# A change to a kernel

A Trainium2 kernel in raw Bass. Each change is traced through the code before it is run; then its result is given, and at the end why.

## The inputs

From the reference program:

~~~python
D_MODEL = 1024
BATCH = 1
SEQ = 512
DEPTH = 2
A_HEADS = 8
A_HEAD_DIM = 64
IDX_HEADS = 8
IDX_DIM = 64
TOPK_MAX = 256
B_HEADS = 8
Q_RANK = 256
KV_RANK = 128
NOPE_DIM = 64
ROPE_DIM = 32
V_DIM = 64
ROPE_THETA = 10000.0
NUM_BUCKETS = 32
MAX_DISTANCE = 128
D_FF = 2816
CONV_WIDTH = 3
Q_BLOCK = 128
LN_EPS = 1e-5
RMS_EPS = 1e-6
DEEPNORM_ALPHA = (2 * DEPTH) ** 0.25
DEEPNORM_BETA = (8 * DEPTH) ** -0.25
A_WIDTH = A_HEADS * A_HEAD_DIM
B_WIDTH = B_HEADS * V_DIM
SPLIT_SIZES = (A_WIDTH, A_WIDTH, A_WIDTH, IDX_HEADS * IDX_DIM, IDX_DIM, IDX_HEADS,
               Q_RANK, KV_RANK, ROPE_DIM, D_MODEL, D_MODEL)
IN_WIDTH = sum(SPLIT_SIZES)
CHUNK = 64
N_A_LAYERS = DEPTH // 2
N_B_LAYERS = DEPTH - N_A_LAYERS
RET_HEADS = 8
RET_QK_DIM = D_MODEL // RET_HEADS
RET_V_DIM = 2 * RET_QK_DIM
RET_QK_WIDTH = RET_HEADS * RET_QK_DIM
RET_WIDTH = RET_HEADS * RET_V_DIM
RET_IN_WIDTH = 2 * RET_QK_WIDTH + 2 * RET_WIDTH
DIFF_HEADS = 8
DIFF_V_DIM = 2 * DIFF_HEAD_DIM
EPS = 1e-6
def setup_inputs(seed=0):
    out = dict(first_inputs(seed))
    for name, value in second_inputs(seed + 1).items():
        if name != "x":
            out[name + "_2"] = value
    return out
def setup_inputs(seed=0):
    import zlib
    import numpy as np
    out = dict(_drawn_inputs(seed))
    spreads = {}
    factors = {'rel_bias': 8.0,
     'b_ada': 4.835,
     'q_norm_g': 8.0,
     'kv_norm_g': 8.0,
     'conv_b': 8.0,
     'kv_norm_2': 3.154,
     'lam_q2_2': 25.488,
     'lam_k2_2': 200.0,
     'sub_norm_b_2': 119.314,
     'lam_k1_2': 4.104}
    for name, (base, spread) in spreads.items():
        noise = np.random.default_rng([zlib.crc32(name.encode()), seed]).standard_normal(out[name].shape)
        drawn = base * np.exp(spread * noise) if base else spread * noise
        out[name] = jnp.asarray(drawn.astype(out[name].dtype))
    for name, factor in factors.items():
        out[name] = (out[name] * factor).astype(out[name].dtype)
    return out
~~~

## The kernel

This version passes the check below. Parts that the changes do not touch are left out, as marked.

~~~python
import math
from contextlib import ExitStack
import numpy as np
import concourse.bass as bass
from concourse import mybir
fp32 = mybir.dt.float32
fp32r = mybir.dt.float32r
bf16 = mybir.dt.bfloat16
i32 = mybir.dt.int32
ALU = mybir.AluOpType
ACT = mybir.ActivationFunctionType
P = 128
D = 1024
S = 512
DEPTH = 2
KD = D // P
NB = S // P
H = 8
HD = 64
# ... lines 20 to 25 left out
ALPHA = (2 * DEPTH) ** 0.25
# ... lines 27 to 29 left out
SLOT = 2048
GSLOT = 11 * P
KB = 1024
SLOT_IDX, SLOT_QK, SLOT_VA, SLOT_GATE, SLOT_UQ, SLOT_UKV, SLOT_BR, SLOT_OUT, SLOT_UP, SLOT_DOWN, SLOTS = (
    0, 4, 8, 10, 18, 19, 20, 24, 28, 50, 66)
TILE_IDX, TILE_QK, TILE_VA, TILE_GATE, TILE_UQ, TILE_UK, TILE_UV, TILE_BR, TILE_OUT, TILE_UP, TILE_DOWN, TILES = (
    0, 8, 16, 20, 36, 44, 48, 52, 68, 76, 120, 128)
HALVES = 9
SLOT2_Q, SLOT2_V, SLOT2_GATE, SLOT2_OUTA, SLOT2_K2, SLOT2_V2, SLOT2_Q2, SLOT2_G2, SLOT2_OUTB, SLOTS2 = (
    0, 8, 16, 24, 32, 36, 40, 44, 48, 52)
TILE2_Q, TILE2_V, TILE2_GATE, TILE2_OUTA, TILE2_K2, TILE2_V2, TILE2_Q2, TILE2_G2, TILE2_OUTB, TILES2 = (
    0, 16, 32, 48, 56, 64, 72, 80, 88, 96)
P_ADA, P_LN1G, P_LN1B, P_LN2G, P_LN2B, P_QN, P_KVN, P_CW, P_CB, P_IW, NP1 = (
    0, 48, 56, 64, 72, 80, 82, 83, 83 + 3 * 44, 83 + 4 * 44, 83 + 4 * 44 + 64)
Q_PRE, Q_POST, Q_KVN, Q_SUB, Q_LAM, NP2 = 0, 16, 32, 40, 41, 41 + 256
C_ID, C_ONE, C_MEAN, C_TRI, C_THR, C_INV, C_SGN, C_LNE, C_RMSE, C_SEL, NC = (
# ... lines 46 to 70 left out
    for at, half in ((D_RC, 64), (D_DC, 32)):
# ... lines 72 to 75 left out
    for at, half in ((D_SW1, 64), (D_SW2, 32)):
# ... lines 77 to 84 left out
def build(nc, a):
    ctx = ExitStack()
    with ctx:
        base = -(-nc.sbuf_base // 64) * 64
        def sb(name, shape, at, dt=fp32):
            return nc.alloc_sbuf_tensor_at(name, shape, dt, offset=base + int(at))
        def sem(name):
            return ctx.enter_context(nc.semaphore(name))
        x = sb("x", [P, KD, S], 0)
        w_raw = [sb(f"w_raw{i}", [P, SLOT], (16 + 8 * i) * KB) for i in range(2)]
        w_hi = [sb(f"w_hi{i}", [P, SLOT], (32 + 8 * i) * KB, fp32r) for i in range(2)]
        w_lo = [sb(f"w_lo{i}", [P, SLOT], (48 + 8 * i) * KB, fp32r) for i in range(2)]
        h_hi = sb("h_hi", [P, KD, S], 64 * KB, fp32r)
        h_lo = sb("h_lo", [P, KD, S], 80 * KB, fp32r)
        at = 96 * KB
        fixed = {}
        def keep(name, cols, dt=fp32):
            nonlocal at
            fixed[name] = sb(name, [P, cols], at, dt)
            at += -(-cols * 4 // 32) * 32
            return fixed[name]
# ... lines 106 to 108 left out
        par = [keep(f"par{i}", NP1) for i in range(DEPTH)]
        assert at - par_at >= 4 * S
        par2 = keep("par2", NP2)
        mod = [keep(f"mod{i}", 48) for i in range(DEPTH)]
        csilu = keep("csilu", 8)
        iw_tok = keep("iw_tok", 32)
        nmax = keep("nmax", 64)
        esum = keep("esum", 64)
# ... lines 117 to 122 stand in the diff
        ln_eps, rms_eps = ck[:, C_LNE:C_LNE + 1], ck[:, C_RMSE:C_RMSE + 1]
        gates = sb("gates", [P, 16, S], 109 * KB)
# ... lines 125 to 146 left out
        m_hi = sb("m_hi", [P, KD, S], 141 * KB, fp32r)
        m_lo = sb("m_lo", [P, KD, S], 157 * KB, fp32r)
# ... lines 149 to 152 left out
        cv = [sb(f"cv{i}", [P, S], 197 * KB + 2 * 2080 + 2048 * i) for i in range(2)]
        ytmp = [sb(f"ytmp{i}", [P, S], (88 + 2 * i) * KB) for i in range(2)]
# ... lines 155 to 160 stand in the diff
        step_m = [sb(f"step_m{i}", [P, S], (175 + i) * KB, bf16) for i in range(8)]
        wb = [sb(f"wb{i}", [P, 4, P], (183 + i) * KB, bf16) for i in range(3)]
# ... lines 163 to 199 left out
        banks = [ctx.enter_context(nc.psum_tensor(f"bank{i}", [P, 512], fp32)) for i in range(8)]
# ... lines 201 to 204 left out
        w_hi_done = sem("w_hi_done")
        w_ready = sem("w_ready")
        tile_done = sem("tile_done")
        tile_evac = sem("tile_evac")
# ... lines 209 to 213 left out
        ada_mod = sem("ada_mod")
# ... lines 215 to 223 left out
        h_hid = sem("h_hid")
        h_ready = sem("h_ready")
# ... lines 226 to 250 left out
        br_hi = sem("br_hi")
# ... lines 252 to 262 stand in the diff
        u_mul = sem("u_mul")
# ... lines 264 to 291 left out
        def tdone(l, t):
            return TILE_PRE + l * TILES + t + 1
        def slot_no(l, m):
            return l * SLOTS + m
        def hidx(l, which):
            return 2 * l + which
# ... lines 298 to 304 left out
        def _(sp):
# ... lines 306 to 326 left out
            def weights_loop(l, m, count, src, at):
                with sp.Fori(0, count // 2) as it:
                    for s in range(2):
                        sp.wait_ge(w_ready, it * 2 + (slot_no(l, m) + s - 1))
                        cols = src.shape[-1]
# ... lines 332 to 339 left out
            for l in range(DEPTH):
# ... lines 341 to 368 left out
                weights_loop(l, SLOT_BR, SLOT_DOWN - SLOT_BR, ws, SLOT_BR - 1)
                for f in range(KD + 1):
# ... lines 371 to 380 stand in the diff
            weights(2, 0, ws[0])
            weights(2, 1, ws[1])
            sp.wait_ge(std_done, 2 * DEPTH)
            sp.dma_start(rope[:, :], tab[:, D_RC:D_DC]).then_inc(tab_loaded, 16)
            sp.dma_start(mean_w, tab[:, D_SW1:D_SW2]).then_inc(tab_loaded, 16)
            sp.wait_ge(x_ready, KD * 2 * DEPTH)
# ... lines 387 to 394 left out
            sp.dma_start(mean_w, tab[:, D_SW2:D_BLK]).then_inc(tab_loaded, 16)
            sp.dma_start(causal, tab[:, D_BLK:D_DEC]).then_inc(tab_loaded, 16)
            weights_loop(2, SLOT2_OUTA, SLOTS2 - SLOT2_OUTA, ws, SLOT2_OUTA)
            for j in range(KD):
                sp.wait_ge(x_ready, (2 * DEPTH + 1) * KD + j + 1)
                sp.dma_start(a["out"][j], x[:, j, :]).then_inc(stored, 16)
# ... lines 401 to 406 stand in the diff
                        r = (first + s) % 2
# ... lines 408 to 424 stand in the diff
                pe.wait_ge(w_ready, slot_no(l, m) + 1)
            def wait_bank(l, t, nbanks=4):
                pe.wait_ge(tile_evac, tdone(l, t - nbanks))
            def mm3(out, w, cols, xh, xl, first, last):
                nc.tensor.matmul(out, w[0][:, cols], xh, start=first, stop=False)
                nc.tensor.matmul(out, w[0][:, cols], xl, start=False, stop=False)
                return nc.tensor.matmul(out, w[1][:, cols], xh, start=False, stop=last)
            def split(l, m):
                r = slot_no(l, m) % 2
                return w_hi[r], w_lo[r]
            def tile(out, w, at, xh, xl, ks, k0=0, first=True, last=True):
                for k in range(ks):
                    ins = mm3(out, w, slice(at + k * P, at + (k + 1) * P), xh[:, k0 + k, :], xl[:, k0 + k, :],
                              first and k == 0, last and k == ks - 1)
                return ins
            def tiles_loop(l, m, t, slots, after_slot=None):
                n = slot_no(l, m)
                with pe.Fori(0, slots // 2) as it:
                    for s in range(2):
                        pe.wait_ge(w_ready, it * 2 + (n + s + 1))
                        for q in range(2):
                            tt = t + 2 * s + q
                            pe.wait_ge(tile_evac, it * 4 + tdone(l, tt - 4))
                            tile(banks[tt % 4][:, :], split(l, m + s), q * D, h_hi, h_lo, KD).then_inc(tile_done, 1)
                        if after_slot:
                            after_slot(it, s)
            def ada_group(first, halves, late):
                pe.wait_ge(ada_used, 2 * (first + halves))
                for j in range(4 * halves):
                    ins = nc.tensor.matmul(banks[6][:, j:j + 1], ada_acc[late][:, j // 4, (j % 4) * P:(j % 4 + 1) * P],
                                           ones[:, 0:1], start=True, stop=True)
                ins.then_inc(ada_sum, 1)
# ... lines 457 to 473 left out
            def attention(l, kind):
# ... lines 475 to 479 left out
                for t in range(NU + 6):
# ... lines 481 to 512 left out
                    if t >= 5 and (t - 5) % H == H - 1:
# ... lines 514 to 519 left out
                                                      ident)
# ... lines 521 to 540 stand in the diff
                                  (h_hi[:, k, m * P:(m + 1) * P], h_lo[:, k, m * P:(m + 1) * P]), slice(0, P),
# ... lines 542 to 558 left out
                for half in range(2):
                    w = split(l, SLOT_VA + half)
                    wait_slot(l, SLOT_VA + half)
                    for m in range(NB):
                        if half == 0:
                            wait_bank(l, TILE_VA + m)
                        for k in range(4):
                            kk = 4 * half + k
                            ins = mm3(banks[m][:, :], (h_hi[:, kk, m * P:(m + 1) * P], h_lo[:, kk, m * P:(m + 1) * P]),
                                      slice(0, P), w[0][:, k * 512:(k + 1) * 512], w[1][:, k * 512:(k + 1) * 512],
                                      kk == 0, kk == KD - 1)
                        if half:
                            ins.then_inc(tile_done, 1)
# ... lines 572 to 585 stand in the diff
                pe.wait_ge(o_evac, NU * (aidx(l, 0) + 1))
                pe.wait_ge(yt_lo, NB * (aidx(l, 0) + 1))
                pe.wait_ge(c_done, 3 * (l + 1))
                w = split(l, SLOT_UQ)
                wait_slot(l, SLOT_UQ)
                for h in range(H):
                    wait_bank(l, TILE_UQ + h)
                    tile(banks[h % 4][:, :], w, h * 2 * P, c_hi, c_lo, 2).then_inc(tile_done, 1)
# ... lines 594 to 606 left out
                with pe.Fori(0, 2) as it:
                    for s in range(2):
                        pe.wait_ge(w_ready, it * 2 + (n + s + 1))
                        for q in range(2):
                            for branch in range(2):
                                b = 2 * q + branch
# ... lines 613 to 659 stand in the diff
                    pe.wait_ge(tile_evac, it * 4 + tdone(l, t + j))
                    pe.wait_ge(qk_ready, it * 4 + (swaps + j + 1))
                    nc.tensor.matmul(banks[4 + j % 2][:, :], matrix,
                                     dst[:, bass.ds(it * 4 + j, 1), :].rearrange("p o s -> p (o s)"),
# ... lines 664 to 820 left out
        def _(act):
# ... lines 822 to 827 left out
            def chain(ins):
                nonlocal n_act
                n_act += 1
                ins.then_inc(act_c, 1)
                act.wait_ge(act_c, n_act)
            def split_hi(l, m, cols=SLOT):
                n = slot_no(l, m)
                act.wait_ge(w_full[n % 2], 16 * (n // 2 + 1))
                A_(w_hi[n % 2][:, 0:cols], w_raw[n % 2][:, 0:cols], ACT.Copy).then_inc(w_hi_done, 1)
# ... lines 837 to 845 left out
            for i in range(NB):
                n = (i + 1) * P
                with act.Fori(0, 4) as it:
                    for half in range(2):
                        act.wait_ge(bias_mm, it * 2 + (i * 8 + half + 3))
                        act.wait_ge(bias_stored[half], it * 16 + 16 * (i * 4 + 1))
                        A_(stage[half][:, 0:n], banks[4 + half][:, 0:n], ACT.Copy).then_inc(bias_out, 1)
                        act.wait_ge(bias_out, it * 2 + (i * 8 + half + 3))
# ... lines 854 to 866 stand in the diff
            def softmax(l, kind):
                Ai = aidx(l, kind)
                for t in range(NU + 7):
# ... lines 870 to 875 left out
                    if 2 <= t <= NU + 1:
# ... lines 877 to 882 left out
                        A_(PT[u % 2][:, 0:n], banks[6 + u % 2][:, 0:n], ACT.Copy).then_inc(pt_evac, 1)
                    if t >= 6 and (t - 6) % H == H - 1:
                        i = (t - 6) // H
# ... lines 886 to 913 stand in the diff
                    if t < 4:
                        evac(l, t, iq[:, t, :]).then_inc(tile_evac, 1)
                    elif t == 4:
                        act.wait_ge(tile_done, tdone(l, t))
                        A_(ik2[0:64, :], banks[0][0:64, :], ACT.Copy)
                        act.wait_ge(kr_ready, l + 1)
                        A_(ik2[64:128, :], banks[0][0:64, :], ACT.Copy).then_inc(tile_evac, 1)
# ... lines 921 to 945 left out
                for t in range(8):
                    out, scale = (qa[:, t, :], HD ** -0.5) if t < 4 else (ka[:, t - 4, :], 1.0)
# ... lines 948 to 980 left out
                for f in range(KD):
                    act.wait_ge(m_ready, l * KD + f + 1)
                    for branch in range(2):
                        evac(l, TILE_BR + 2 * f + branch, br[2 * (f % 2) + branch][:, :]).then_inc(tile_evac, 1)
                    if f % 2:
                        split_hi(l, SLOT_BR + f // 2 + 2)
# ... lines 987 to 1002 stand in the diff
                        j0 = l * KF + s
                        act.wait_ge(conv, it * 8 + (4 * j0 + 4))
                        act.wait_ge(u_ready, it * 2 + (j0 + 1))
                        for c in range(2):
                            act.wait_ge(tile_done, it * 4 + tdone(l, t + c))
# ... lines 1008 to 1010 left out
                            A_(cv[c][:, :], banks[(t + c) % 4][:, :], ACT.Identity, bias=b, scale=w2
                               ).then_inc(tile_evac, 1)
# ... lines 1013 to 1016 left out
                        A_(u_hi[:, bass.ds(it * 2 + s, 1), :].rearrange("p o s -> p (o s)"), cv[0][:, :], ACT.Copy
                           ).then_inc(u_hid, 1)
                for f in range(KD):
# ... lines 1020 to 1034 stand in the diff
                A_(out[:, :], banks[4][:, :], ACT.Sqrt, bias=rms_eps, scale=1.0 / D).then_inc(std_done, 1)
            def take_h(which):
                for j in range(KD):
                    act.wait_ge(h_tmp, KD * which + j + 1)
                    A_(h_hi[:, j, :], ht[j % 2][:, :], ACT.Copy).then_inc(h_hid, 1)
# ... lines 1040 to 1047 left out
            def values_loop(m, t, groups, dst, half):
                with act.Fori(0, groups) as it:
                    act.wait_ge(half_done, it + (DEPTH * HALVES + half + 1))
                    split_hi_loop(it, 2, m + 2)
                    for b in range(NB):
                        act.wait_ge(tile_done, it * 4 + tdone(2, t + b))
                        A_(dst[:, b, bass.ds(it * 512, 512)], banks[b][:, :], ACT.Copy).then_inc(tile_evac, 1)
                    split_hi_loop(it, 2, m + 3)
            def gate_loop(m, t, slots, dst):
                with act.Fori(0, slots // 2) as it:
                    for q in range(4):
                        act.wait_ge(tile_done, it * 4 + tdone(2, t + q))
                        A_(dst[:, bass.ds(it * 4 + q, 1), :].rearrange("p o s -> p (o s)"), banks[q][:, :], ACT.Silu
# ... lines 1061 to 1068 stand in the diff
            act.wait_ge(qk_ready, 2 + 16)
            gate_loop(SLOT2_GATE, TILE2_GATE, 8, gr)
            for U in range(NB * H):
                act.wait_ge(r_var, U + 1)
                A_(bst[:, 32 + U % 2:33 + U % 2], bst[:, 16 + 2 * (U % 2) + 1:18 + 2 * (U % 2)], ACT.Sqrt, bias=rms_eps
# ... lines 1074 to 1079 left out
            A_(y_hi[:, 14:16, 3 * P:], yt[1][:, :, :], ACT.Copy).then_inc(ry_hi, 1)
            k0 = KD * (2 * DEPTH + 1)
            for f in range(KD):
                evac(2, TILE2_OUTA + f, y2[:, f, :], 2).then_inc(tile_evac, 1)
                split_hi(2, SLOT2_OUTA + f + 2)
                act.wait_ge(tile_evac, tdone(2, TILE2_OUTA + f))
# ... lines 1086 to 1092 stand in the diff
            values_loop(SLOT2_V2, TILE2_V2, 2, v2, 4)
            take_h(2)
# ... lines 1095 to 1133 left out
            k0 = KD * (2 * DEPTH + 3)
# ... lines 1135 to 1143 left out
        def _(dve):
# ... lines 1145 to 1150 left out
            def chain(ins):
                nonlocal n_dve
                n_dve += 1
                ins.then_inc(dve_c, 1)
                dve.wait_ge(dve_c, n_dve)
            def f32(ap):
                return ap.bitcast(fp32)
# ... lines 1158 to 1186 left out
            def ada_halves(number, count, late, part):
                with dve.Fori(0, count) as it:
                    acc = ada_acc[late][:, bass.ds(it + part, 1), :].rearrange("p o s -> p (o s)")
                    ring = (ada_early, ada_late)[late]
                    for s in range(2):
                        dve.wait_ge(ada_full[s], it * 16 + 16 * (number + 1))
                        for k in range(4):
                            c = csilu[:, 4 * s + k:4 * s + k + 1]
                            w = ring[s][:, k * 512:(k + 1) * 512]
                            if s == 0 and k == 0:
                                ins = V.tensor_scalar(acc, w, c, None, ALU.mult)
                            else:
                                ins = V.scalar_tensor_tensor(acc, w, c, acc, ALU.mult, ALU.add)
                            if k < 3:
                                ins.then_inc(ada_step, 1)
                                dve.wait_ge(ada_step, it * 6 + (number * 6 + 3 * s + k + 1))
                            else:
                                ins.then_inc(ada_used, 1)
                                dve.wait_ge(ada_used, it * 2 + (number * 2 + s + 1))
            def ada_take(l, group):
                dve.wait_ge(ada_sum, 2 * l + group + 1)
                cols = slice(16, 48) if group else slice(0, 16)
                chain(V.tensor_tensor(mod[l][:, cols], banks[6][:, 0:cols.stop - cols.start], par[l][:, cols], ALU.add))
                first = 32 if group else 8
                V.tensor_scalar(mod[l][:, first:first + 8], mod[l][:, first:first + 8], 1.0, None, ALU.add
                                ).then_inc(ada_mod, 1)
            for i in range(NB):
                n = (i + 1) * P
                with dve.Fori(0, 4) as it:
                    for half in range(2):
                        dve.wait_ge(bias_mm, it * 2 + (i * 8 + half + 1))
                        for g in range(4):
                            V.tensor_scalar(step_m[half * 4 + g][:, 0:n], posf[:, 0:n],
                                            qpos[:, bass.ds(it * 8 + (i * 32 + half * 4 + g), 1)], None, ALU.is_le
                                            ).then_inc(step_ready, 1)
                if i == 0:
                    dve.wait_ge(c_ready, 1)
# ... lines 1224 to 1234 stand in the diff
                U = Ai * NU + t
                n = (i + 1) * P
# ... lines 1237 to 1249 left out
            def softmax(l, kind):
                Ai = aidx(l, kind)
                for t in range(NU + 7):
# ... lines 1253 to 1265 left out
                    if t >= 6 and (t - 6) % H == H - 1:
                        i = (t - 6) // H
                        dve.wait_ge(yt_hi, Ai * NB + i + 1)
                        at = (slice(None), slice(4 * kind, 4 * kind + 4), slice(i * P, (i + 1) * P))
# ... lines 1270 to 1292 stand in the diff
                dve.wait_ge(tile_done, tdone(l, 4))
# ... lines 1294 to 1329 left out
                for i in range(1, NB):
                    n = (i + 1) * P
                    sc = sel[:, sel_at[i]:sel_at[i] + n]
# ... lines 1333 to 1351 left out
                for f in range(KD):
                    p, q = br[2 * (f % 2)], br[2 * (f % 2) + 1]
                    dve.wait_ge(tile_evac, tdone(l, TILE_BR + 2 * f))
                    V.tensor_tensor(p[:, :], p[:, :], gates[:, f, :], ALU.mult)
                    dve.wait_ge(tile_evac, tdone(l, TILE_BR + 2 * f + 1))
                    chain(V.tensor_tensor(q[:, :], q[:, :], gates[:, KD + f, :], ALU.mult))
                    V.tensor_tensor(p[:, :], p[:, :], q[:, :], ALU.add).then_inc(br_sum, 1)
                    dve.wait_ge(br_hi, l * KD + f + 1)
                    dve.wait_ge(br_sum, l * KD + f + 1)
# ... lines 1361 to 1368 stand in the diff
                    for s in range(2):
                        t = TILE_UP + 2 * s
# ... lines 1371 to 1386 left out
                        j = bass.ds(it * 2 + s, 1)
# ... lines 1388 to 1398 stand in the diff
                    dve.wait_ge(std_done, 2 * DEPTH + e + 1)
                    chain(V.reciprocal(rstd[:, :], rstd[:, :]))
                for j in range(KD + 1):
                    if j < KD:
                        dve.wait_ge(h_ready, KD * hidx(2, which) + j - 1)
# ... lines 1404 to 1445 left out
            def ret_gate(U):
                h, i = divmod(U, NB)
                at = (slice(None), slice(2 * h, 2 * h + 2), slice(i * P, (i + 1) * P))
# ... lines 1449 to 1453 left out
            def ret_lo(U):
                h, i = divmod(U, NB)
                at = (slice(None), slice(2 * h, 2 * h + 2), slice(i * P, (i + 1) * P))
# ... lines 1457 to 1575 left out
    stream, par, down, ukv, ada = [], [], [], [], []
# ... lines 1577 to 1579 left out
        at = np.cumsum([0, 512, 512, 512, 512, 64, 8, 256, 128, 32, 1024, 1024])
# ... lines 1581 to 1610 left out
        cols(sub_norm_b_2[0], 1), np.broadcast_to(lam, (P, 256))], axis=1)
    rel = np.asarray(rel_bias)
    before = np.concatenate([np.zeros((1, H), f), rel[:-1]])
# ... lines 1614 to 1633 left out
~~~

## The check

Each version is built for the chip and then run in the instruction-level simulator with its race detector on. The run must end, and the outputs must be finite and agree with the reference within bounds. A version can fail by a data race, a semaphore race, a deadlock, NaN or inf, wrong values, a read of memory that it has not written, or a refusal by the build. The simulator fills memory that was never written with NaN and refuses most reads of bytes that still belong to an earlier tile.

## Change 1, to the kernel above

~~~diff
--- before.py
+++ after.py
@@ -117,6 +117,7 @@
         rsum = keep("rsum", 64)
         top8 = keep("top8", 8)
         small = keep("small", 32)
+        ln_gb = keep("ln_gb", 16)
         assert at <= 109 * KB, at
         ident, ones, mean_w = ck[:, C_ID:C_ID + P], ck[:, C_ONE:C_ONE + P], ck[:, C_MEAN:C_MEAN + P]
         causal = ck[:, C_TRI:C_TRI + 512]
@@ -155,6 +156,10 @@
         ht = [sb(f"ht{i}", [P, S], (187 + 2 * i) * KB) for i in range(2)]
         sq = [sb(f"sq{i}", [P, S], (191 + 2 * i) * KB) for i in range(2)]
         rstd = sb("rstd", [P, S], 195 * KB)
+        ln_sq = [sb(f"ln_sq{i}", [P, S], (197 + 2 * i) * KB) for i in range(2)]
+        ln_shift = sb("ln_shift", [P, S], 201 * KB)
+        ln_rstd = sb("ln_rstd", [P, S], 203 * KB)
+        ln_mean = sb("ln_mean", [P, S], 205 * KB)
         ada_early = [sb(f"ada_early{i}", [P, SLOT], (109 + 8 * i) * KB) for i in range(2)]
         ada_late = [sb(f"ada_late{i}", [P, SLOT], (64 + 8 * i) * KB) for i in range(2)]
         ada_acc = [sb("ada_acc_early", [P, 8, 512], 125 * KB), sb("ada_acc_late", [P, 4, 512], 80 * KB)]
@@ -252,11 +257,17 @@
         m_ready = sem("m_ready")
         z_ready = sem("z_ready")
         mean_done = sem("mean_done")
+        shift_ready = sem("shift_ready")
         zc_ready = sem("zc_ready")
         sq_ready = sem("sq_ready")
         sq_used = sem("sq_used")
+        rest_done = sem("rest_done")
+        rest_ready = sem("rest_ready")
+        var_ready = sem("var_ready")
         std_done = sem("std_done")
+        zs_ready = sem("zs_ready")
         zn_ready = sem("zn_ready")
+        gb_ready = sem("gb_ready")
         x_ready = sem("x_ready")
         conv = sem("conv")
         silu = sem("silu")
@@ -371,10 +382,10 @@
                     if f < KD:
                         for s in range(2):
                             weights(l, SLOT_DOWN + 2 * f + s, a["w_down"][l, 2 * f + s])
-                    if l == 0 and 1 <= f <= 4:
-                        if f == 1:
+                    if l == 0 and f < 4:
+                        if f == 0:
                             sp.wait_ge(tile_done, tdone(0, TILE_DOWN - 1))
-                        for k in range(22 + 2 * f, 24 + 2 * f):
+                        for k in range(24 + 2 * f, 26 + 2 * f):
                             ada(k, ada_late)
             ws = a["w_stream2"]
             tab = a["consts2"]
@@ -401,6 +412,11 @@
             sp.wait_ge(stored, 16 * KD)
         @block.gpsimd
         def _(pool):
+            def lo(n, cols=SLOT):
+                r = n % 2
+                pool.wait_ge(w_hi_done, n + 1)
+                nc.gpsimd.tensor_tensor(w_lo[r][:, 0:cols], w_raw[r][:, 0:cols],
+                                        w_hi[r][:, 0:cols].bitcast(fp32), ALU.subtract).then_inc(w_ready, 1)
             def lo_loop(first, count, cols):
                 with pool.Fori(0, count // 2) as it:
                     for s in range(2):
@@ -408,17 +424,29 @@
                         pool.wait_ge(w_hi_done, it * 2 + (first + s + 1))
                         nc.gpsimd.tensor_tensor(w_lo[r][:, 0:cols], w_raw[r][:, 0:cols],
                                                 w_hi[r][:, 0:cols].bitcast(fp32), ALU.subtract).then_inc(w_ready, 1)
+            def norm_sub(l, which):
+                k = 2 * l + which
+                pool.wait_ge(rest_ready, k + 1)
+                pool.wait_ge(zc_ready, KD * (k + 1))
+                for f in range(2, KD):
+                    nc.gpsimd.tensor_tensor(x[:, f, :], x[:, f, :], ln_mean[:, :], ALU.subtract).then_inc(zs_ready, 1)
+            lo(slot_no(0, 0))
+            lo(slot_no(0, 1))
             for l in range(DEPTH):
                 n = slot_no(l, 0)
-                lo_loop(n, SLOT_UQ, SLOT)
-                for m, cols in ((SLOT_UQ, SLOT), (SLOT_UKV, 1024)):
-                    r = (n + m) % 2
-                    pool.wait_ge(w_hi_done, n + m + 1)
-                    nc.gpsimd.tensor_tensor(w_lo[r][:, 0:cols], w_raw[r][:, 0:cols],
-                                            w_hi[r][:, 0:cols].bitcast(fp32), ALU.subtract).then_inc(w_ready, 1)
-                lo_loop(n + SLOT_BR, SLOT_DOWN - SLOT_BR, SLOT)
+                lo_loop(n + 2, SLOT_UQ - 2, SLOT)
+                lo(n + SLOT_UQ)
+                lo(n + SLOT_UKV, 1024)
+                lo_loop(n + SLOT_BR, SLOT_UP - SLOT_BR, SLOT)
+                lo(n + SLOT_UP)
+                norm_sub(l, 0)
+                lo(n + SLOT_UP + 1)
+                lo_loop(n + SLOT_UP + 2, SLOT_DOWN - SLOT_UP - 2, SLOT)
                 lo_loop(n + SLOT_DOWN, SLOTS - SLOT_DOWN, GSLOT)
-            lo_loop(slot_no(2, 0), SLOTS2, SLOT)
+                lo(n + SLOTS)
+                norm_sub(l, 1)
+                lo(n + SLOTS + 1)
+            lo_loop(slot_no(2, 2), SLOTS2 - 2, SLOT)
         @block.tensor
         def _(pe):
             def wait_slot(l, m):
@@ -521,20 +549,61 @@
                         ins.then_inc(yt_done, 1)
             def stat(w, bank, src, f, first=0):
                 return nc.tensor.matmul(banks[bank][:, :], w, src, start=(f == first), stop=(f == KD - 1))
-            def variance(l, which):
+            def norm_stats(l, which, f):
                 k = 2 * l + which
-                for f in range(KD):
-                    pe.wait_ge(sq_ready, k * KD + f + 1)
-                    stat(mean_w, 5, sq[f % 2][:, :], f).then_inc(sq_used, 1)
+                def first_mean(j):
+                    pe.wait_ge(z_ready, 4 * k + j + 1)
+                    ins = nc.tensor.matmul(banks[4][:, :], mean_w, x[:, j, :], start=(j == 0), stop=(j == 3))
+                    if j == 3:
+                        ins.then_inc(mean_done, 1)
+                def rest(j):
+                    pe.wait_ge(zc_ready, KD * k + j + 1)
+                    ins = nc.tensor.matmul(banks[5][:, :], mean_w, x[:, j, :], start=(j == 4), stop=(j == KD - 1))
+                    if j == KD - 1:
+                        ins.then_inc(rest_done, 1)
+                def square(j):
+                    pe.wait_ge(sq_ready, KD * k + j + 1)
+                    nc.tensor.matmul(banks[7][:, :], mean_w, ln_sq[j % 2][:, :], start=(j == 0), stop=(j == KD - 1)
+                                     ).then_inc(sq_used, 1)
+                if 1 <= f <= 4:
+                    first_mean(f - 1)
+                elif f == 5:
+                    square(0)
+                    square(1)
+                elif f == 6:
+                    square(2)
+                    square(3)
+                    rest(4)
+                    square(4)
+                elif f == 7:
+                    for j in range(5, KD):
+                        rest(j)
+                        square(j)
+            def slot_tiles(l, m, t):
+                wait_slot(l, m)
+                for q in range(2):
+                    wait_bank(l, t + q)
+                    tile(banks[(t + q) % 4][:, :], split(l, m), q * D, h_hi, h_lo, KD).then_inc(tile_done, 1)
+            def first_slot(l, m, t, xh, xl, ready, count, nbanks=4):
+                w = split(l, m)
+                wait_slot(l, m)
+                for q in range(2):
+                    wait_bank(l, t + q, nbanks)
+                for k in range(KD):
+                    pe.wait_ge(ready, count + k + 1)
+                    for q in range(2):
+                        ins = mm3(banks[q][:, :], w, slice(q * D + k * P, q * D + (k + 1) * P), xh[:, k, :], xl[:, k, :],
+                                  k == 0, k == KD - 1)
+                        if k == KD - 1:
+                            ins.then_inc(tile_done, 1)
             def wait_h(l, which):
                 pe.wait_ge(h_ready, KD * (hidx(l, which) + 1))
             for l in range(DEPTH):
-                wait_h(l, 0)
-                tiles_loop(l, SLOT_IDX, TILE_IDX, 4)
+                first_slot(l, SLOT_IDX, TILE_IDX, h_hi, h_lo, h_ready, KD * hidx(l, 0))
+                for m in range(1, 4):
+                    slot_tiles(l, SLOT_IDX + m, TILE_IDX + 2 * m)
                 pe.wait_ge(ada_mod, 2 * l + 1)
                 pe.wait_ge(iw_ready, 2 * l + 1)
-                if l:
-                    pe.wait_ge(zn_ready, KD * 2)
                 for m in range(NB):
                     for k in range(KD):
                         ins = mm3(banks[5][:, m * 8:m * 8 + 8],
@@ -572,14 +641,9 @@
                     if half == 0:
                         ins.then_inc(half_done, 1)
                 pe.wait_ge(c_stdd, 2 * (l + 1))
-                for m in range(2):
-                    wait_slot(l, SLOT_GATE + m)
-                    for q in range(2):
-                        t = TILE_GATE + 2 * m + q
-                        wait_bank(l, t)
-                        tile(banks[t % 4][:, :], split(l, SLOT_GATE + m), q * D, h_hi, h_lo, KD).then_inc(tile_done, 1)
-                    if m == 0:
-                        ada_group(12 * l + 4, 8, 0)
+                slot_tiles(l, SLOT_GATE, TILE_GATE)
+                ada_group(12 * l + 4, 8, 0)
+                slot_tiles(l, SLOT_GATE + 1, TILE_GATE + 2)
                 tiles_loop(l, SLOT_GATE + 2, TILE_GATE + 4, 6)
                 pe.wait_ge(ada_mod, 2 * l + 2)
                 attention(l, 0)
@@ -613,47 +677,32 @@
                                 pe.wait_ge(tile_evac, it * 8 + tdone(l, TILE_BR + 4 * s + b - 4))
                                 tile(banks[b][:, :], split(l, SLOT_BR + s), q * D + branch * 512, h_hi, h_lo, 4,
                                      4 * branch).then_inc(tile_done, 1)
-                pe.wait_ge(m_ready, 2 + KD * (l + 1))
-                for f in range(KD):
+                first_slot(l, SLOT_OUT, TILE_OUT, m_hi, m_lo, m_ready, 2 + KD * l, 2)
+                norm_stats(l, 0, 1)
+                for f in range(2, KD):
                     if f % 2 == 0:
                         wait_slot(l, SLOT_OUT + f // 2)
                     wait_bank(l, TILE_OUT + f, 2)
                     tile(banks[f % 2][:, :], split(l, SLOT_OUT + f // 2), (f % 2) * D, m_hi, m_lo, KD
                          ).then_inc(tile_done, 1)
-                    if f:
-                        pe.wait_ge(z_ready, KD * 2 * l + f)
-                        stat(mean_w, 4, x[:, f - 1, :], f - 1)
-                pe.wait_ge(z_ready, KD * (2 * l + 1))
-                stat(mean_w, 4, x[:, KD - 1, :], KD - 1).then_inc(mean_done, 1)
-                variance(l, 0)
-                wait_h(l, 1)
-                tiles_loop(l, SLOT_UP, TILE_UP, SLOT_DOWN - SLOT_UP)
-                pe.wait_ge(zn_ready, KD * (2 * l + 1))
-                def down(f, it=0):
+                    norm_stats(l, 0, f)
+                first_slot(l, SLOT_UP, TILE_UP, h_hi, h_lo, h_ready, KD * hidx(l, 1))
+                slot_tiles(l, SLOT_UP + 1, TILE_UP + 2)
+                tiles_loop(l, SLOT_UP + 2, TILE_UP + 4, SLOT_DOWN - SLOT_UP - 2)
+                def down(f):
                     for s in range(2):
                         if f == 0:
                             pe.wait_ge(u_ready, 1 + KF * l + 11 * (s + 1))
-                        pe.wait_ge(w_ready, it * 4 + slot_no(l, SLOT_DOWN + 2 * f + s) + 1)
+                        wait_slot(l, SLOT_DOWN + 2 * f + s)
                         if s == 0:
-                            pe.wait_ge(tile_evac, it * 2 + tdone(l, TILE_DOWN + f - 2))
+                            wait_bank(l, TILE_DOWN + f, 2)
                         ins = tile(banks[f % 2][:, :], split(l, SLOT_DOWN + s), 0, u_hi, u_lo, 11, 11 * s, s == 0, s == 1)
                         ins.then_inc(tile_done if s else half_done, 1)
-                down(0)
-                down(1)
-                pe.wait_ge(z_ready, KD * (2 * l + 1) + 1)
-                stat(mean_w, 4, x[:, 0, :], 0)
-                with pe.Fori(0, 3) as it:
-                    for q in range(2):
-                        down(2 + q, it)
-                        pe.wait_ge(z_ready, it * 2 + (KD * (2 * l + 1) + 2 + q))
-                        nc.tensor.matmul(banks[4][:, :], mean_w,
-                                         x[:, bass.ds(it * 2 + (1 + q), 1), :].rearrange("p o s -> p (o s)"),
-                                         start=False, stop=False)
-                if l == 0:
-                    ada_group(12, 4, 1)
-                pe.wait_ge(z_ready, KD * (2 * l + 2))
-                stat(mean_w, 4, x[:, KD - 1, :], KD - 1).then_inc(mean_done, 1)
-                variance(l, 1)
+                for f in range(KD):
+                    down(f)
+                    if l == 0 and f == 6:
+                        ada_group(12, 4, 1)
+                    norm_stats(l, 1, f)
             def swap_loop(l, m, t, slots, dst, swaps, matrix):
                 n = slot_no(l, m)
                 def swap(it, j):
@@ -854,13 +903,12 @@
                         act.dma_start(bias_dram[:, bass.ds(it * 32 + (i * P + half * 16), 16), 0:n],
                                       stage[half][:, 0:n]
                                       ).then_inc(bias_stored[half], 16)
-            def make_h(l, which, j):
-                k = KD * hidx(l, which) + j
+            def make_h(j):
                 if j >= 2:
-                    act.wait_ge(h_ready, k - 1)
-                sh, sc = mod[l][:, 24 * which + j:24 * which + j + 1], mod[l][:, 24 * which + 8 + j:24 * which + 9 + j]
-                A_(ht[j % 2][:, :], x[:, j, :], ACT.Identity, bias=sh, scale=sc)
-                A_(h_hi[:, j, :], x[:, j, :], ACT.Identity, bias=sh, scale=sc).then_inc(h_hid, 1)
+                    act.wait_ge(h_ready, j - 1)
+                how = dict(bias=mod[0][:, j:j + 1], scale=mod[0][:, 8 + j:9 + j])
+                A_(ht[j % 2][:, :], x[:, j, :], ACT.Identity, **how)
+                A_(h_hi[:, j, :], x[:, j, :], ACT.Identity, **how).then_inc(h_hid, 1)
             def evac(l, t, out, nb=4, **how):
                 act.wait_ge(tile_done, tdone(l, t))
                 return A_(out, banks[t % nb][:, :], how.pop("func", ACT.Copy), **how)
@@ -886,28 +934,59 @@
                         act.wait_ge(yt_done, Ai * NB + i + 1)
                         A_(h_hi[:, 4 * kind:4 * kind + 4, i * P:(i + 1) * P],
                            banks[2][:, :].rearrange("p (j q) -> p j q", j=4), ACT.Copy).then_inc(yt_hi, 1)
+            def norm_tile(l, which, t, f, split_after=None):
+                k = 2 * l + which
+                if 2 <= f < 6:
+                    act.wait_ge(z_ready, 4 * k + f - 1)
+                elif f >= 6:
+                    act.wait_ge(zc_ready, KD * k + f - 1)
+                gate = 16 + 24 * which + f
+                evac(l, t + f, ytmp[f % 2][:, :], 2, scale=mod[l][:, gate:gate + 1]).then_inc(tile_evac, 1)
+                if f == 4:
+                    act.wait_ge(mean_done, k + 1)
+                    A_(ln_shift[:, :], banks[4][:, :], ACT.Copy, scale=2.0).then_inc(shift_ready, 1)
+                if split_after and f < 7:
+                    split_hi(l, *split_after)
+                for j in ((), (), (), (), (0, 1), (2, 3), (4, 5, 6), (7,))[f]:
+                    act.wait_ge(zc_ready, KD * k + j + 1)
+                    if k * KD + j >= 2:
+                        act.wait_ge(sq_used, k * KD + j - 1)
+                    A_(ln_sq[j % 2][:, :], x[:, j, :], ACT.Square).then_inc(sq_ready, 1)
+                if split_after and f == 7:
+                    split_hi(l, *split_after)
             def norm_tail(l, which):
                 k = 2 * l + which
-                for f in range(KD):
-                    act.wait_ge(zc_ready, k * KD + f + 1)
-                    if k * KD + f >= 2:
-                        act.wait_ge(sq_used, k * KD + f - 1)
-                    A_(sq[f % 2][:, :], x[:, f, :], ACT.Square).then_inc(sq_ready, 1)
-                act.wait_ge(sq_used, (k + 1) * KD)
-                A_(rstd[:, :], banks[5][:, :], ACT.Sqrt, bias=ln_eps).then_inc(std_done, 1)
+                act.wait_ge(var_ready, k + 1)
+                A_(ln_rstd[:, :], ln_rstd[:, :], ACT.Sqrt, bias=ln_eps).then_inc(std_done, 1)
                 g, b = (P_LN1G, P_LN1B) if which == 0 else (P_LN2G, P_LN2B)
+                last = k == 2 * DEPTH - 1
+                if not last:
+                    act.wait_ge(gb_ready, k + 1)
+                    for j in range(KD):
+                        act.wait_ge(zn_ready, k * KD + j + 1)
+                        if j >= 2:
+                            act.wait_ge(h_ready, KD * (k + 1) + j - 1)
+                        how = dict(bias=ln_gb[:, 8 + j:9 + j], scale=ln_gb[:, j:j + 1])
+                        A_(ht[j % 2][:, :], x[:, j, :], ACT.Identity, **how)
+                        A_(h_hi[:, j, :], x[:, j, :], ACT.Identity, **how).then_inc(h_hid, 1)
+                    act.wait_ge(h_hid, KD * (k + 2))
                 for f in range(KD):
                     act.wait_ge(zn_ready, k * KD + f + 1)
                     A_(x[:, f, :], x[:, f, :], ACT.Identity, bias=par[l][:, b + f:b + f + 1],
                        scale=par[l][:, g + f:g + f + 1]).then_inc(x_ready, 1)
+                    if last:
+                        rms_square(0, f, x, sq)
+            def rms_square(e, f, src, dst):
+                if e in (0, 2):
+                    act.wait_ge(x_ready, KD * (2 * DEPTH + e // 2) + f + 1 - (KD if e == 0 else 0))
+                act.wait_ge(sq_used, KD * (2 * DEPTH + e) + f - 1)
+                A_(dst[f % 2][:, :], src[:, f, :], ACT.Square).then_inc(sq_ready, 1)
             act.wait_ge(x_loaded, 16)
             for l in range(DEPTH):
-                if l:
-                    act.wait_ge(x_ready, KD * 2 * l)
-                act.wait_ge(ada_mod, 2 * l + 1)
-                for j in range(KD):
-                    make_h(l, 0, j)
                 if l == 0:
+                    act.wait_ge(ada_mod, 1)
+                    for j in range(KD):
+                        make_h(j)
                     split_hi(0, 0)
                     split_hi(0, 1)
                 for t in range(8):
@@ -987,16 +1066,8 @@
                     act.wait_ge(br_sum, l * KD + f + 1)
                     A_(m_hi[:, f, :], br[2 * (f % 2)][:, :], ACT.Copy).then_inc(br_hi, 1)
                 for f in range(KD):
-                    if f >= 2 or l:
-                        act.wait_ge(z_ready, 2 * l * KD + f - 1)
-                    evac(l, TILE_OUT + f, ytmp[f % 2][:, :], 2, scale=mod[l][:, 16 + f:17 + f]).then_inc(tile_evac, 1)
-                    if f % 2:
-                        split_hi(l, SLOT_OUT + f // 2 + 2)
+                    norm_tile(l, 0, TILE_OUT, f, (SLOT_OUT + f // 2 + 2,) if f % 2 else None)
                 norm_tail(l, 0)
-                act.wait_ge(x_ready, KD * (2 * l + 1))
-                act.wait_ge(ada_mod, 2 * l + 2)
-                for j in range(KD):
-                    make_h(l, 1, j)
                 with act.Fori(0, KF // 2) as it:
                     for s in range(2):
                         t = TILE_UP + 2 * s
@@ -1020,15 +1091,11 @@
                     act.wait_ge(half_done, HALVES * l + 2 + f)
                     cols = GSLOT if f < KD - 1 else SLOT
                     split_hi(l, SLOT_DOWN + 2 * f + 2, cols)
-                    act.wait_ge(z_ready, KD * (2 * l + 1) + f - 1)
-                    evac(l, TILE_DOWN + f, ytmp[f % 2][:, :], 2, scale=mod[l][:, 40 + f:41 + f]).then_inc(tile_evac, 1)
-                    split_hi(l, SLOT_DOWN + 2 * f + 3, cols)
+                    norm_tile(l, 1, TILE_DOWN, f, (SLOT_DOWN + 2 * f + 3, cols))
                 norm_tail(l, 1)
             def rms_squares(e, src, dst, out):
-                k0 = KD * (2 * DEPTH + e)
                 for f in range(KD):
-                    act.wait_ge(sq_used, k0 + f - 1)
-                    A_(dst[f % 2][:, :], src[:, f, :], ACT.Square).then_inc(sq_ready, 1)
+                    rms_square(e, f, src, dst)
                 rms_root(e, out)
             def rms_root(e, out):
                 act.wait_ge(sq_used, KD * (2 * DEPTH + e + 1))
@@ -1061,8 +1128,7 @@
                            ).then_inc(tile_evac, 1)
                         if q % 2:
                             split_hi_loop(it, 2, m + q // 2 + 2)
-            act.wait_ge(x_ready, KD * 2 * DEPTH)
-            rms_squares(0, x, sq, rstd)
+            rms_root(0, rstd)
             take_h(0)
             raw_loop(SLOT2_Q, TILE2_Q, 8, qk[:, :, :, :].rearrange("p h w s -> p (h w) s"))
             values_loop(SLOT2_V, TILE2_V, 4, vr, 0)
@@ -1086,7 +1152,6 @@
                 act.wait_ge(sq_used, k0 + f - 1)
                 A_(sqp[f % 2][:, :], y2[:, f, :], ACT.Square).then_inc(sq_ready, 1)
             rms_root(1, rstdp)
-            act.wait_ge(x_ready, KD * (2 * DEPTH + 1))
             rms_squares(2, x, sq, rstd)
             take_h(1)
             raw_loop(SLOT2_K2, TILE2_K2, 4, k2)
@@ -1224,11 +1289,9 @@
                 ada_halves(i, 1, 0, i)
             dve.wait_ge(rope_ready, 1)
             chain(V.tensor_scalar(rope[64:128, S:2 * S], rope[64:128, S:2 * S], ck[64:128, C_SGN:C_SGN + 1], None, ALU.mult))
-            def lo_h(l, which):
-                for j in range(KD):
-                    k = KD * hidx(l, which) + j
-                    dve.wait_ge(h_hid, k + 1)
-                    V.tensor_tensor(h_lo[:, j, :], ht[j % 2][:, :], f32(h_hi[:, j, :]), ALU.subtract).then_inc(h_ready, 1)
+            def lo_h(n, j):
+                dve.wait_ge(h_hid, KD * n + j + 1)
+                V.tensor_tensor(h_lo[:, j, :], ht[j % 2][:, :], f32(h_hi[:, j, :]), ALU.subtract).then_inc(h_ready, 1)
             def logits(l, kind, t):
                 Ai = aidx(l, kind)
                 i, h = units[t]
@@ -1270,23 +1333,55 @@
                         V.tensor_tensor(h_lo[at], banks[2][:, :].rearrange("p (j q) -> p j q", j=4), f32(h_hi[at]),
                                         ALU.subtract).then_inc(yt_lo, 1)
             def residual(l, which, t, f):
+                k = 2 * l + which
+                if f == 4:
+                    dve.wait_ge(shift_ready, k + 1)
+                    dve.wait_ge(z_ready, 4 * (k + 1))
+                    for j in range(4):
+                        V.tensor_tensor(x[:, j, :], x[:, j, :], ln_shift[:, :], ALU.subtract).then_inc(zc_ready, 1)
+                    for j in range(4, KD):
+                        ins = V.scalar_tensor_tensor(x[:, j, :], x[:, j, :], ALPHA, ln_shift[:, :], ALU.mult, ALU.subtract)
+                    chain(ins)
                 dve.wait_ge(tile_evac, tdone(l, t + f))
-                V.scalar_tensor_tensor(x[:, f, :], x[:, f, :], ALPHA, ytmp[f % 2][:, :], ALU.mult, ALU.add
-                                       ).then_inc(z_ready, 1)
+                if f < 4:
+                    V.scalar_tensor_tensor(x[:, f, :], x[:, f, :], ALPHA, ytmp[f % 2][:, :], ALU.mult, ALU.add
+                                           ).then_inc(z_ready, 1)
+                else:
+                    V.tensor_tensor(x[:, f, :], x[:, f, :], ytmp[f % 2][:, :], ALU.add).then_inc(zc_ready, 1)
+            def affine(l, which):
+                k = 2 * l + which
+                g, b = (P_LN1G, P_LN1B) if which == 0 else (P_LN2G, P_LN2B)
+                m, at = (mod[l], 24) if which == 0 else (mod[l + 1], 0)
+                dve.wait_ge(ada_mod, k + 2)
+                V.tensor_tensor(ln_gb[:, 0:8], par[l][:, g:g + 8], m[:, at + 8:at + 16], ALU.mult)
+                chain(V.tensor_tensor(ln_gb[:, 8:16], par[l][:, b:b + 8], m[:, at + 8:at + 16], ALU.mult))
+                V.tensor_tensor(ln_gb[:, 8:16], ln_gb[:, 8:16], m[:, at:at + 8], ALU.add).then_inc(gb_ready, 1)
             def norm_tail(l, which):
                 k = 2 * l + which
-                dve.wait_ge(mean_done, k + 1)
-                dve.wait_ge(z_ready, (k + 1) * KD)
-                for f in range(KD):
-                    V.tensor_tensor(x[:, f, :], x[:, f, :], banks[4][:, :], ALU.subtract).then_inc(zc_ready, 1)
+                dve.wait_ge(rest_done, k + 1)
+                V.tensor_copy(ln_mean[:, :], banks[5][:, :]).then_inc(rest_ready, 1)
+                dve.wait_ge(rest_ready, k + 1)
+                chain(V.tensor_tensor(ln_rstd[:, :], ln_mean[:, :], ln_mean[:, :], ALU.mult))
+                dve.wait_ge(sq_used, KD * (k + 1))
+                V.tensor_tensor(ln_rstd[:, :], banks[7][:, :], ln_rstd[:, :], ALU.subtract).then_inc(var_ready, 1)
+                dve.wait_ge(zc_ready, KD * (k + 1))
+                for f in range(2):
+                    ins = V.tensor_tensor(x[:, f, :], x[:, f, :], ln_mean[:, :], ALU.subtract)
+                chain(ins)
                 dve.wait_ge(std_done, k + 1)
-                chain(V.reciprocal(rstd[:, :], rstd[:, :]))
-                dve.wait_ge(zc_ready, (k + 1) * KD)
-                for f in range(KD):
-                    V.tensor_tensor(x[:, f, :], x[:, f, :], rstd[:, :], ALU.mult).then_inc(zn_ready, 1)
+                chain(V.reciprocal(ln_rstd[:, :], ln_rstd[:, :]))
+                last = k == 2 * DEPTH - 1
+                for f in range(KD + 1):
+                    if f < KD:
+                        if f >= 2:
+                            dve.wait_ge(zs_ready, 6 * k + f - 1)
+                        V.tensor_tensor(x[:, f, :], x[:, f, :], ln_rstd[:, :], ALU.mult).then_inc(zn_ready, 1)
+                    if f and not last:
+                        lo_h(k + 1, f - 1)
             ada_take(0, 0)
+            for j in range(KD):
+                lo_h(0, j)
             for l in range(DEPTH):
-                lo_h(l, 0)
                 ada_halves(12 * l + 4, 2, 0, 0)
                 chain(V.tensor_copy(iw_hi[:, :], par[l][:, P_IW:P_IW + 64]))
                 V.tensor_tensor(iw_lo[:, :], par[l][:, P_IW:P_IW + 64], f32(iw_hi[:, :]), ALU.subtract).then_inc(iw_ready, 1)
@@ -1361,8 +1456,9 @@
                     V.tensor_tensor(m_lo[:, f, :], p[:, :], f32(m_hi[:, f, :]), ALU.subtract).then_inc(m_ready, 1)
                 for f in range(KD):
                     residual(l, 0, TILE_OUT, f)
+                    if f == 4:
+                        affine(l, 0)
                 norm_tail(l, 0)
-                lo_h(l, 1)
                 V.memset(up[0][:, 0:2], 0.0)
                 chain(V.memset(up[1][:, 0:2], 0.0))
                 with dve.Fori(0, KF // 2) as it:
@@ -1388,11 +1484,12 @@
                         V.tensor_tensor(u_lo[:, j, :].rearrange("p o s -> p (o s)"), cv[0][:, :],
                                         f32(u_hi[:, j, :].rearrange("p o s -> p (o s)")), ALU.subtract).then_inc(u_ready, 1)
                 for f in range(KD):
-                    if l == 0 and 2 <= f <= 5:
-                        ada_halves(10 + f, 1, 1, f - 2)
+                    if l == 0 and f < 4:
+                        ada_halves(12 + f, 1, 1, f)
+                    if l == 0 and f == KD - 1:
+                        ada_take(1, 0)
+                        affine(0, 1)
                     residual(l, 1, TILE_DOWN, f)
-                if l == 0:
-                    ada_take(1, 0)
                 norm_tail(l, 1)
             def rms_h(which, gain, e):
                 if e is not None:
~~~

### Trace

1. Hunks in diff order.
 - `ln_gb` is added (16 columns), and `ln_sq`, `ln_shift`, `ln_rstd`, `ln_mean` at 197–207 KB.
 - New semaphores: `shift_ready`, `rest_done`, `rest_ready`, `var_ready`, `zs_ready`, `gb_ready`.
 - SP issues the late `ada` halves for `f < 4`.
 - Pool gets `lo`, a re-cut slot sequence and `norm_sub`, which writes `x[:, 2..7, :]`.
 - PE: `variance` becomes `norm_stats` (banks 4, 5, 7), and `slot_tiles`, `first_slot` and a static `down` appear.
 - ACT: `make_h` serves layer 0 only; `norm_tile`, a new `norm_tail` and `rms_square` appear.
 - DVE: per-tile `lo_h`, new `residual`, `affine`, `norm_tail`; the `ada_halves` calls move.

2. Space. `cv[1]` ends at 197·1024 + 4160 + 4096 = 209984 bytes. `ln_mean` ends at 207·1024 = 211968. The Trainium skill's SBUF page gives about 208 KiB usable, which is above the end of `ln_mean`. The value of `nc.sbuf_base` is not printed. `ln_gb` adds 64 bytes below an assert on `at`, whose total cannot be formed from the printed lines. Neither is a shown fault.

3. Pool slots. Layer 0 takes slots 0 and 1, then `lo_loop(n + 2, 16)` covers 2–17, then 18, 19, then 20–27, 28, `norm_sub`, 29, 30–49, 50–65, 66, `norm_sub`, 67. Layer 1 starts at 66 + 2. The tail is `lo_loop(slot_no(2, 2), 50)`. Every slot appears once and in order, and each pair count is even.

4. Can PE, ACT and Pool block each other around `norm_sub`? ACT splits slot 28 at f = 5, and slot 29 at f = 7 only after its last square. Pool takes 28 before `norm_sub` and 29 after. PE's `first_slot(l, SLOT_UP, ...)` needs only 28 and `h_ready`. In the down phase `split_hi` of slot 66 comes before the evacuation at f = 7 and that of 67 after the squares, matching Pool's order. No cycle appears.

5. Statistics for k = 0. DVE raises `z_ready` to 4 at f = 0..3. PE's `first_mean(3)` runs after tile 4 and raises `mean_done`. ACT at f = 4 evacuates tile 4, waits `mean_done` 1, and writes `ln_shift` as twice bank 4. DVE waits `shift_ready` 1 and subtracts from x[0..3], bringing `zc_ready` to 4; x[4..7] become ALPHA·x − shift, closed by `chain`. Then f = 4..7 bring `zc_ready` to 8. The first four shifted blocks sum to zero, assuming `mean_w` holds 1/D, so bank 5 over blocks 4..7 is the full mean of the shifted data, and bank 7 minus its square is the variance. The formula stands.

6. Does the square ring stall? At f = 6, ACT squares 4, 5, 6 wait `sq_used` 3, 4, 5. PE at f = 6 issues squares 2, 3, `rest(4)`, square 4, giving `sq_used` 5. ACT square 7 waits `sq_used` 6, met by PE's square 5 at f = 7. It moves.

7. Affine. `ada_mod` is awaited at k + 2: 2, 3 and 4 for k = 0, 1, 2. `affine(0, 1)` follows `ada_take(1, 0)`, which waits `ada_sum` 3 from `ada_group(12, 4, 1)` after `down(6)`. That group waits `ada_used` 32, reached by `ada_halves(15)` at f = 3. SP's loads at f = 3 need the halves taken at f = 2 and the residual before them, and these depend on weight slots loaded earlier. `gb_ready` reaches 3 and is awaited at 1, 2, 3; the last norm skips it. The product of g with the scale, and b times the scale plus the shift, agree with the old two-stage form.

8. Banks after the removed waits. `first_slot` at TILE_IDX with l = 1 waits only for down tile 4, though banks 0 and 1 last held tiles 6 and 7. Its first matmul also waits `h_ready`, which follows DVE's residual 7 and hence the evacuation of tile 7. TILE_OUT uses nbanks 2 and waits tiles 66 and 67. `m_ready` reaches 2 + 8(l + 1) at k = 7, the old full wait. Bank 5's old `zn_ready` wait is covered through `h_ready`.

9. Overlap of `ln_sq` with `up`, and of `ln_shift`, `ln_rstd`, `ln_mean` with `cv`. In norm 0, DVE waits all `sq_used` before its `up` memset. ACT waits eight `zn_ready`, each block from 2 on being multiplied after `zs_ready`, before it writes `cv`. In norm 1 the first writes of these buffers follow the DVE conv loop through `z_ready` or `zc_ready`. These close.

10. Who reads `x` while Pool rewrites it? Pool's waits are `rest_ready, k + 1` and `zc_ready, KD * (k + 1)`; then it writes x[2], ..., x[7] in place. `rest_ready` comes from DVE's copy of bank 5 after `rest_done`. PE's f = 7 order is rest 5, square 5, rest 6, square 6, rest 7, square 7, and `rest_done` sits on rest 7. Square 6 required `sq_ready` 8k + 7, so ACT's reads of x[0..6] are finished before `rest_done`.

11. Is ACT's read of x[7] covered too? At f = 7 ACT waits `zc_ready` 8k + 8 and `sq_used` 8k + 6, then runs `A_(ln_sq[1][:, :], x[:, 7, :], ACT.Square)`, raising `sq_ready` to 8k + 8. Only PE's square 7 waits for that value, and it is issued after rest 7, so `rest_done` does not imply it. DVE's copy waits `rest_done` alone; its `sq_used` KD·(k + 1) wait comes after the copy that releases Pool. Pool waits neither `sq_ready` nor `sq_used`.

12. Could Pool's neighbours supply the order? For which = 0, `lo(n + SLOT_UP)` waits for the split at f = 5. For which = 1, `lo(n + SLOTS)` waits for the split at the head of f = 7, before square 7. `lo(... + 1)`, whose split follows square 7, stands after `norm_sub`. Five subtractions delay Pool's x[7], but they are no wait: the Trainium skill's overview says engines run independently and synchronise only through semaphores. Thus Pool's write of x[:, 7, :] and ACT's read of it are unordered. If Pool came first, the square would take mean-subtracted data.

13. DVE's own subtraction touches x[0] and x[1] after all `sq_used`, and its multiplies of x[2..7] follow `zs_ready`, so those are ordered. PE's rest reads of x[4..7] precede `rest_done`.

14. The forecast is a data race on x[:, 7, :] at the first norm, between Pool's `norm_sub` and ACT's last square, present on every schedule as a missing order. The deadlock and semaphore counts close. The left-out buffer lines and `base` remain lesser risks. A pass would need the detector to judge by actual time rather than by order.

Verdict before the run: it fails with a data race (chance of passing: 13 in 100).

### Result

The version failed with a data race.

~~~text
RaceCondition: Single-core race (core 0)
WRITE(x_49) without proper synchronization with prior op READ(x_49) which is Activation instruction #386, but this WRITE is only synchronized with Activation instructions through #385.
Prior Instruction I-10316 : ACT Activation wait:S[sq_used]>=6 out=[dt.float32@ln_sq1_121_set:[[512, 128], [1, 512]]] in=[dt.float32@x_49_set+3584:[[4096, 128], [1, 512]], 0, 1, 0] func=ActivationFunctionType.Square  update:S[sq_ready]++1
Current Instruction I-814 :  PL TensorTensor out=[dt.float32@x_49_set+3584:[[4096, 128], [1, 512]]] in=[dt.float32@x_49_set+3584:[[4096, 128], [1, 512]], dt.float32@ln_mean_124_set:[[512, 128], [1, 512]]] op=AluOpType.subtract  update:S[zs_ready]++1
~~~

## Trying a fix

Step 11 found this. The prior read, Activation #386 on `x_49_set+3584`, is its square of x[7] into `ln_sq1`; I-814 is the x[7] subtraction in Pool's `norm_sub`, ordered only through #385. Pool needs the increment that #386 itself makes, `sq_ready` to KD·(k + 1).

~~~diff
--- before.py
+++ after.py
@@ -429,4 +429,5 @@
                 pool.wait_ge(rest_ready, k + 1)
                 pool.wait_ge(zc_ready, KD * (k + 1))
+                pool.wait_ge(sq_ready, KD * (k + 1))
                 for f in range(2, KD):
                     nc.gpsimd.tensor_tensor(x[:, f, :], x[:, f, :], ln_mean[:, :], ALU.subtract).then_inc(zs_ready, 1)
~~~

`sq_ready` reaches 8, 16, 24 and 32 exactly at the last square of each norm, so all of ACT's square reads precede Pool's writes; the later RMS squares only come after those counts. No cycle appears: square 7 needs `zc_ready` and `sq_used`, and neither depends on the slot after `norm_sub`. No memory is added. The remaining risk is a second fault in buffers or waits among the left-out lines. Chance of passing: 84 in 100.

The patched version deadlocked.

~~~text
DeadlockException: Deadlock detected!
simulate(): machine quiescent with 39 timeline(s) still parked — deadlock:
  core 0 I-12060: parked on SemWait { wait: SyncWait { sync_type: semaphore, id: 169, ant_name: Some("x_ready"), wait_mode: sem_ge_imm, wait_value: Some(41), wait_reg: None }, receive_overhead_ns: 4 }
  core 0 I-16691: parked on SemWait { wait: SyncWait { sync_type: semaphore, id: 165, ant_name: Some("std_done"), wait_mode: sem_ge_imm, wait_value: Some(7), wait_reg: None }, receive_overhead_ns: 7 }
  core 0 I-16693: parked on DeviceAcquire { device: Engine { engine: DVE, component: WAIT_STAGE }, role: OTHER, parts: DeviceParts { mask: 65535, mode: 0 } }
  core 0 I-17489: parked on SemWait { wait: SyncWait { sync_type: semaphore, id: 106, ant_name: Some("w_ready"), wait_mode: sem_ge_reg, wait_value: None, wait_reg: Some("SP_tmp_722") }, receive_overhead_ns: 0 }
[cut]
~~~

### A second try, on top of the first

The race on x[:, 7, :] is gone; the run went further and shows a fault which that race hid. `x_ready` 41 fits `rms_square(2, 0, ...)`: KD·(2·DEPTH + 2 // 2) + 0 + 1 = 41. The four norms bring the count to 32, and the removed line `act.wait_ge(x_ready, KD * (2 * DEPTH + 1))` shows the next update of x reaching 40. SP's stores take 41 to 48 for the final x, which depends on these squares. DVE's `std_done` 7 is 2·DEPTH + e + 1 for e = 2, the root behind the squares; the `w_ready` line likely follows, and the rest is cut. The change subtracts KD only for e = 0. The squares need at most 40; waiting for all 40 also keeps the old order towards buffers in left-out lines, which waits of 33 + f might not.

~~~diff
--- before.py
+++ after.py
@@ -980,5 +980,5 @@
             def rms_square(e, f, src, dst):
                 if e in (0, 2):
-                    act.wait_ge(x_ready, KD * (2 * DEPTH + e // 2) + f + 1 - (KD if e == 0 else 0))
+                    act.wait_ge(x_ready, KD * (2 * DEPTH - 1) + f + 1 if e == 0 else KD * (2 * DEPTH + 1))
                 act.wait_ge(sq_used, KD * (2 * DEPTH + e) + f - 1)
                 A_(dst[f % 2][:, :], src[:, f, :], ACT.Square).then_inc(sq_ready, 1)
~~~

For e = 0 the counts stay 25 to 32, as run already. For e = 2 every square waits for 40, the value that the earlier version waited for at this place, so the circular wait is gone and `std_done` can reach 7. No buffer or semaphore is added. What follows is almost unchanged code, so the remaining risk lies in a later race or in the numerical agreement of the new norm, which no run has yet compared. Chance of passing: 88 in 100.

The patched version passed the check.

The run confirms that the waits close the race and end the hang; the first hunk ran alone and left the hang, the second did not run alone, and the patched version was not run on a chip. The cure adds more order than needed. Blocks 2 to 6 were already safe through `rest_done`, so Pool gives up their overlap with the last square. The wait for 40 gives up the block-by-block start at e = 2, as a precaution towards left-out buffers, which is a guess.

## Why change 1 failed

The rule that decides the race is the overview page's: engines run in parallel and synchronise only through semaphores. Before the change DVE made every subtraction, the squares waited for `zc_ready`, and the multiplies of x followed `std_done`, which ACT raised after its squares. The change adds a second subtraction in place, after the squares, and gives blocks 2 to 7 of it to Pool without an equal wait; DVE's own blocks 0 and 1 wait for all of `sq_used`.

A second fault lay behind it: a wait must not ask for a count whose last increment depends on what stands behind the wait. The squares with e = 2 asked for 41 and more, while the wait that the change removed there asked for 40.

On a chip the order is equally missing. Five Pool subtractions come first, so a wrong square may never occur in practice; not run.

The trace in hindsight. The forecast of the race was right, and steps 10 to 12 decided it.

Step 8 is false: "waits only for down tile 4". `first_slot` waits tiles 0 − 4 and 1 − 4 of layer 1, which are layer 0's 124 and 125, so down tiles 4 and 5. Its conclusion through `h_ready` holds.

Step 14 is false: "The deadlock and semaphore counts close". The hang on `x_ready` after the first try shows it: no step of the trace recounted `rms_square` with e = 2.

Step 4's "needs only 28 and `h_ready`" is too narrow: `first_slot` at TILE_UP also waits for the evacuation of tiles 72 and 73. ACT does those before it splits slot 29, so the conclusion holds.

Step 7's account of SP's ring loads rested on left-out lines. The patched version passed, so step 2's doubt about `base` brought no build refusal.

To carry over. When an in-place update is added or moves to another engine, check that its waits cover the last read of each block by every engine. A semaphore raised before its engine has waited for another engine's last read does not cover that read. Where a wait for a whole count is split into one per block, recount it for every caller.
